# A change to a kernel

A Trainium2 kernel in Tile. Each change is traced through the code before it is run; then its result is given, and at the end why.

## The inputs

From the reference program:

~~~python
D_MODEL = 1024
BATCH = 1
SEQ = 1024
DEPTH = 2
CHUNK = 64
D_MIX = D_MODEL
D_RET = D_MIX // 2
D_SB = D_MIX - D_RET
RET_HEADS = 4
RET_HEAD_DIM = D_RET // RET_HEADS
SB_HEADS = 8
SB_HEAD_DIM = D_SB // SB_HEADS
Q_BLOCK = 128
ROPE_BASE = 10000.0
EPS = 1e-6
ADA_SCALE = 0.2
SPLIT_SIZES = [D_RET] * 4 + [D_SB] * 4
D_IN = sum(SPLIT_SIZES)
kernel_name = "hybrid_retention_stickbreaking_block"
_drawn_inputs = setup_inputs
def setup_inputs(seed: int = 0) -> dict:
    key = jax.random.key(seed)
    ks = jax.random.split(key, 8)
    f32 = jnp.float32
    x = jax.random.normal(ks[0], (BATCH, SEQ, D_MODEL), f32)
    c = jax.random.normal(ks[1], (BATCH, D_MODEL), f32)
    norm_g = 1.0 + 0.02 * jax.random.normal(ks[2], (DEPTH, D_MODEL), f32)
    w_ada = jax.random.normal(ks[3], (DEPTH, D_MODEL, 3 * D_MODEL), f32) * (ADA_SCALE * D_MODEL ** -0.5)
    b_ada = 0.02 * jax.random.normal(ks[4], (DEPTH, 3 * D_MODEL), f32)
    w_in = jax.random.normal(ks[5], (DEPTH, D_MODEL, D_IN), f32) * (D_MODEL ** -0.5)
    w_out = jax.random.normal(ks[6], (DEPTH, D_MIX, D_MODEL), f32) * (D_MIX ** -0.5)
    final_g = 1.0 + 0.02 * jax.random.normal(ks[7], (D_MODEL,), f32)
    return {"x": x, "c": c, "norm_g": norm_g, "w_ada": w_ada, "b_ada": b_ada,
            "w_in": w_in, "w_out": w_out, "final_g": final_g}
def setup_inputs(seed=0):
    import zlib
    import numpy as np
    out = dict(_drawn_inputs(seed))
    spreads = {}
    factors = {'norm_g': 8.0, 'b_ada': 3.616, 'final_g': 2.861}
    for name, (base, spread) in spreads.items():
        noise = np.random.default_rng([zlib.crc32(name.encode()), seed]).standard_normal(out[name].shape)
        drawn = base * np.exp(spread * noise) if base else spread * noise
        out[name] = __import__('jax').numpy.asarray(drawn.astype(out[name].dtype))
    for name, factor in factors.items():
        out[name] = (out[name] * factor).astype(out[name].dtype)
    return out
~~~

## The kernel

This version passes the check below.

~~~python
import math
from contextlib import ExitStack
import numpy as np
import concourse.bass as bass
import concourse.tile as tile
from concourse import mybir
from concourse._compat import with_exitstack
from concourse.masks import make_identity
F16 = mybir.dt.float16
BF16 = mybir.dt.bfloat16
F32 = mybir.dt.float32
AF = mybir.ActivationFunctionType
ALU = mybir.AluOpType
PSUM = bass.MemoryType.PSUM
DRAM = bass.MemoryType.DRAM
P = 128
S = 1024
D = 1024
DEPTH = 2
NK = D // P
NT = S // P
CH = 512
EPS = 1e-6
WS = 256.0
HS = 1.0
DS = 1.0 / (WS * HS)
AS = 256.0
def retention_constants():
    f = np.float32
    lg = np.log1p(-(f(2.0) ** (f(-5.0) - np.arange(4, dtype=f)))).astype(f)
    i = np.arange(P, dtype=f)
    m, c = i[:, None], i[None, :]
    same = (i[:, None] // 64) == (i[None, :] // 64)
    later = (c // 64) > (m // 64)
    scale = f(P ** -0.5)
    mask = np.zeros((P, 4, P), f)
    qdec = np.exp((i[:, None] + f(1.0)) * lg[None, :]).astype(np.float64)
    for h in range(4):
        dec = np.exp((np.abs(c - m) - (c + 1)).astype(np.float64) * lg[h])
        mask[:, h] = np.where(same | later, dec * np.exp((m - 127.0) * lg[h]), 0.0)
    kdec = (np.exp((f(127.0) - i)[:, None] * lg[None, :]) * scale).astype(f)
    bdec = [float(np.exp(f(P) * lg[h])) for h in range(4)]
    cols = np.concatenate([kdec * f(DS), EPS / qdec ** 2], 1).astype(f)
    return mask, cols, bdec
def rotary_constants():
    f = np.float32
    inv = (f(10000.0) ** (-np.arange(64, dtype=f) / f(64))).astype(f)
    ang = (np.arange(S, dtype=f)[:, None] * inv[None, :]).astype(f)
    cs = np.stack([np.cos(ang.astype(np.float64)), np.sin(ang.astype(np.float64))]) * DS
    return np.ascontiguousarray(
        cs.astype(f).reshape(2, NT, P, 64).transpose(2, 1, 0, 3)
    )
def diagonal_mask():
    i = np.arange(P)
    return np.where(i[None, :] < i[:, None], 0.0, -1e30).astype(np.float32)
MASK, COLS, BDEC = retention_constants()
class Engine:
    def __init__(self, flow, kind, real):
        self.flow, self.kind, self.real = flow, kind, real
    def __getattr__(self, name):
        real = getattr(self.real, name)
        def run(*args, **kw):
            ins_ = real(*args, **kw)
            outs = [kw.get("out", args[0] if args else None)]
            ins = [a for a in (*args[0 if "out" in kw else 1:], *(v for k, v in kw.items() if k != "out"))
                   if isinstance(a, bass.AP)]
            outs += [kw["accum_out"]] if "accum_out" in kw else []
            self.flow.note(self.kind, name, outs, ins)
            self.flow.log.append((ins_, self.kind, self.flow.st_, self.flow.clock[self.kind], outs[0].tensor.name))
        return run
class Flow:
    def __init__(self):
        self.clock = dict(pe=0.0, act=0.0, dve=0.0, pool=0.0, dma=0.0)
        self.streams = []
        self.done = {}
        self.ready = {}
        self.used = {}
        self.rings = {}
        self.big = set()
        self.bank = {}
        self.log = []
        self.end = 0.0
        self.n = 0
    def ring(self, tile, tag, bufs):
        r = self.rings.setdefault(tag, [])
        if len(r) >= bufs:
            self.used[tile.tensor.name] = self.used.get(r[-bufs], 0.0)
        r.append(tile.tensor.name)
        return tile
    def price(self, kind, name, outs, ins):
        n = outs[0].free_size()
        if kind == "pe":
            passes = 4 if ins[0].dtype == F32 else 1
            if name == "transpose":
                return 109 if passes == 4 else 64
            return max(n / 2.4, 30) * passes * (0.6 if outs[0].shape[0] == 64 else 1) + 2
        if kind == "act":
            scales = sum(1 for a in ins[1:] if a.free_size() == 1)
            return n / 1.2 + (51 if ins[0].space == PSUM else 93) + 93 * scales
        if kind == "dve":
            n = max([n] + [a.free_size() for a in ins])
            return (n + 65) / 0.96
        if kind == "pool":
            return (464 if name == "tensor_tensor" else 156) if n == 1 else 93 + 2.53 * n
        return outs[0].free_nbytes() * 128 / 360 + 50
    def part(self, a):
        name = a.tensor.name
        return (name, a.offset) if name in self.big else name
    def note(self, kind, name, outs, ins):
        t = self.clock[kind]
        for a in ins:
            t = max(t, self.ready.get(self.part(a), 0.0))
        for a in outs:
            t = max(t, self.used.get(a.tensor.name, 0.0))
        for a in (*ins, *outs):
            if a.space == PSUM:
                t = max([t] + [e + 60 for k, e in self.bank.get(a.tensor.name, {}).items() if k != kind])
        if kind == "dma":
            t = max(t, self.clock["pe"])
        e = t + self.price(kind, name, outs, ins)
        self.clock[kind] = e
        self.st_ = t
        for a in (*ins, *outs):
            if a.space == PSUM:
                self.bank.setdefault(a.tensor.name, {})[kind] = e
            if a.tensor.name not in self.big:
                self.used[a.tensor.name] = max(self.used.get(a.tensor.name, 0.0), e)
        e += 1900 if kind == "dma" else 60
        for a in outs:
            self.ready[self.part(a)] = max(self.ready.get(self.part(a), 0.0), e)
        self.end = e
    def mark(self, key):
        self.done[key] = self.end
    def spawn(self, rank, gen, needs=(), room=None, eng=None):
        self.n += 1
        self.streams.append([rank, self.n, gen, needs, room, eng, self.clock["pe"]])
    def at(self, s):
        rank, n, gen, needs, room, eng, t = s
        if room is not None and not room():
            return None
        for k in needs:
            if isinstance(k, bass.AP):
                t = max(t, self.ready[self.part(k)])
            elif k in self.done:
                t = max(t, self.done[k])
            else:
                return None
        if eng is not None:
            t = max(t, self.clock[eng] - 300)
        return t
    def run(self):
        while self.streams:
            can = [(t, s) for t, s in ((self.at(s), s) for s in self.streams) if t is not None]
            if not can:
                raise RuntimeError("no stream can go on: " + "; ".join(
                    f"{s[2].__name__} {[k for k in s[3] if isinstance(k, tuple)]}" for s in self.streams))
            ready = [s for t, s in can if t <= self.clock["pe"]]
            if ready:
                s = min(ready, key=lambda s: s[:2])
            else:
                t, s = min(can, key=lambda c: (c[0], c[1][0], c[1][1]))
                for m_ in self.streams:
                    if m_[0] == MAIN:
                        why = str([k[:2] if isinstance(k, tuple) else k.tensor.name for k in m_[3] if (self.done.get(k, 1e12) if isinstance(k, tuple) else self.ready[self.part(k)]) > self.clock["pe"]]) + (" room" if m_[4] is not None and not m_[4]() else "") + getattr(m_[2].gi_yieldfrom, "__name__", "")
                        self.why = getattr(self, "why", {}); self.why[why] = self.why.get(why, 0) + t - self.clock["pe"]
                self.clock["pe"] = t
            try:
                r = next(s[2])
            except StopIteration:
                self.streams.remove(s)
                continue
            r = r if isinstance(r, tuple) else (r,)
            s[3:6] = (*r, *((), None, None)[len(r):])
class Room:
    def __init__(self, n):
        self.n = n
    def has(self, n=1):
        return lambda: self.n >= n
DRAIN, FEED, RETAIN, NORM, ATTEND, ADAPT, MAIN = range(7)
@with_exitstack
def trunk(ctx: ExitStack, tc, x, c, norm_g, w_ada, b_ada, w_in, w_out, final_g,
          rot, rmask, rcols, dmask, out):
    nc = tc.nc
    flow = Flow()
    pe, act, dve, pool, sp = (Engine(flow, k, e) for k, e in (
        ("pe", nc.tensor), ("act", nc.scalar), ("dve", nc.vector), ("pool", nc.gpsimd), ("dma", nc.sync)))
    const = ctx.enter_context(tc.tile_pool(name="const", bufs=1))
    big = ctx.enter_context(tc.tile_pool(name="big", bufs=1))
    wk = ctx.enter_context(tc.tile_pool(name="wk", bufs=2))
    ps = ctx.enter_context(tc.tile_pool(name="ps", bufs=2, space=PSUM))
    dram = ctx.enter_context(tc.tile_pool(name="dram", bufs=1, space=DRAM))
    ctx.enter_context(tc.manual_schedule())
    N4 = 6
    room4, roomq, roomv, rooms = Room(N4), Room(2), Room(2), Room(2)
    roomr, roomw, rooma = Room(2), Room(2), Room(1)
    roomat, roomst, roomt, roomrot = Room(4), Room(3), Room(4), Room(2)
    def f4(name):
        return flow.ring(wk.tile([P, 1024], F32, tag="f4", bufs=N4, name=name), "f4", N4)
    def f2(name, tag="f2", bufs=4):
        return flow.ring(wk.tile([P, 512], F32, tag=tag, bufs=bufs, name=name), tag, bufs)
    def bank(name, tag="g", bufs=5):
        return flow.ring(ps.tile([P, 512], F32, tag=tag, bufs=bufs, name=name), tag, bufs)
    def apart(tile):
        flow.big.add(tile.tensor.name)
        return tile
    ident = const.tile([P, P], F32, name="ident")
    make_identity(nc, ident)
    identb = const.tile([P, P], BF16, name="identb")
    dve.tensor_copy(identb, ident)
    ones = const.tile([P, P], F32, name="ones")
    pool.memset(ones, 1.0)
    nhalf = const.tile([P, 1], F32, name="nhalf")
    pool.memset(nhalf, -0.5)
    x_v = x.rearrange("o (b p) d -> (o b) p d", p=P)
    out_v = out.rearrange("o (b p) d -> (o b) p d", p=P)
    x1 = dram.tile([NT, P, D], F32, name="x1")
    x2 = dram.tile([NT, P, D], F32, name="x2")
    c_sb = const.tile([P, NK], F32, name="c_sb")
    sp.dma_start(out=c_sb, in_=c.rearrange("o (p k) -> (o p) k", k=NK))
    rows = const.tile([64, P], F32, name="rows")
    sp.dma_start(out=rows[0:48], in_=b_ada.rearrange("l (r q) -> (l r) q", q=P))
    sp.dma_start(out=rows[48:64], in_=norm_g.rearrange("l (r q) -> (l r) q", q=P))
    c_act = const.tile([P, NK], F32, name="c_act")
    act.activation(c_act, c_sb, AF.Sigmoid)
    dve.tensor_mul(c_act, c_act, c_sb)
    bg = const.tile([P, 64], F32, name="bg")
    bgp = bank("bgp")
    pe.transpose(bgp[:, :64], rows, ident[:64, :64])
    dve.tensor_copy(bg, bgp[:, :64])
    rcols_sb = const.tile([P, 8], F32, name="rcols_sb")
    dmask_sb = const.tile([P, P], BF16, name="dmask_sb")
    def load_constants():
        d32 = f2("d32")
        sp.dma_start(out=d32[:, :P], in_=dmask)
        dve.tensor_copy(dmask_sb, d32[:, :P])
        sp.dma_start(out=rcols_sb, in_=rcols)
    shs = [const.tile([P, NK], F32, name=f"sh{l}") for l in range(DEPTH)]
    s1s = [const.tile([P, NK], F32, name=f"s1{l}") for l in range(DEPTH)]
    gates = {}
    def staged(srcs, use, ahead=2):
        sts = []
        for k in range(len(srcs)):
            while len(sts) < min(k + ahead + 1, len(srcs)):
                if len(sts) > k and not roomst.n:
                    break
                yield (), roomst.has()
                roomst.n -= 1
                st = f2("wst", "wst", 3)
                src = srcs[len(sts)]
                dst = st if len(src.shape) == 2 else st.rearrange("p (s q) -> p s q", s=4)
                sp.dma_start(out=dst, in_=src)
                sts.append(st)
            yield [sts[k]], None, "dve"
            yield from use(k, sts[k])
            roomst.n += 1
    def ada_half(l, third, hf):
        acc = f2("acc", "ada", 1)
        src = w_ada[l].rearrange("(p k) f -> p k f", k=NK)
        f0 = third * D + hf * 512
        def use(k, st):
            if k == 0:
                dve.tensor_scalar(acc, st, c_act[:, 0:1], None, op0=ALU.mult)
            else:
                dve.scalar_tensor_tensor(out=acc, in0=st, scalar=c_act[:, k:k + 1], in1=acc,
                                         op0=ALU.mult, op1=ALU.add)
            yield ()
        yield from staged([src[:, k, f0:f0 + 512] for k in range(NK)], use)
        yield [acc]
        return acc
    def modulation(l):
        for third, m in ((1, s1s[l]), (0, shs[l])):
            for hf in range(2):
                acc = yield from ada_half(l, third, hf)
                pt = bank("pm")
                for k in range(4):
                    pe.matmul(pt[:, k:k + 1], acc[:, k * P:(k + 1) * P], ones[:, 0:1],
                              start=True, stop=True)
                c0 = l * 24 + third * 8 + hf * 4
                dve.tensor_add(m[:, hf * 4:hf * 4 + 4], pt[:, :4], bg[:, c0:c0 + 4])
            if third == 1:
                dve.tensor_scalar(m, m, 1.0, HS, op0=ALU.add, op1=ALU.mult)
                dve.tensor_mul(m, m, bg[:, 48 + l * 8:48 + l * 8 + 8])
            else:
                dve.tensor_scalar(m, m, HS, None, op0=ALU.mult)
        flow.mark(("mod", l))
    def gate_rows(l):
        gate = wk.tile([P, D], F32, tag="gate", bufs=1, name="gate")
        sp.dma_start(out=gate, in_=b_ada[l:l + 1, 2 * D:3 * D].broadcast_to([P, D]))
        for hf in range(2):
            acc = yield from ada_half(l, 2, hf)
            pt = bank("pg")
            pe.matmul(pt, ones, acc, start=True, stop=True)
            gs = gate[:, hf * 512:(hf + 1) * 512]
            dve.tensor_add(gs, pt, gs)
        gates[l] = gate
        flow.mark(("gate", l))
    def adapt(l):
        yield from gate_rows(l)
        if l + 1 < DEPTH:
            yield from modulation(l + 1)
    def rstd_of(xt, junk):
        ss = wk.tile([P, 1], F32, tag="ss", bufs=4, name="ss")
        act.activation(junk, xt, AF.Square, accum_out=ss)
        ms = wk.tile([P, 1], F32, tag="ms", bufs=4, name="ms")
        pool.tensor_scalar(ms, ss, 1.0 / D, EPS, op0=ALU.mult, op1=ALU.add)
        r = wk.tile([P, 1], F32, tag="rs", bufs=4, name="rs")
        pool.tensor_tensor(out=r, in0=ms, in1=nhalf[:, 0:1], op=ALU.pow)
        return r
    def normalised(xt):
        xn = f4("xn")
        r = rstd_of(xt, xn)
        yield [r]
        act.mul(xn, xt, r[:, 0:1])
        return xn
    H = {}
    def h_chunk(l, ch, xns):
        if ch == 0:
            H[l] = (apart(big.tile([P, NK, S], F16, tag="hh", name="hh")),
                    apart(big.tile([P, NK, S], F16, tag="hl", name="hl")))
        hh, hl = H[l]
        for k in range(NK):
            yield xns, roomt.has(), "dve"
            roomt.n -= 1
            pt = bank("pht")
            for j in range(4):
                pe.transpose(pt[:, j * P:(j + 1) * P], xns[j][:, k * P:(k + 1) * P], ident)
            h32 = f2("h32")
            dve.tensor_scalar(h32, pt, s1s[l][:, k:k + 1], shs[l][:, k:k + 1],
                              op0=ALU.mult, op1=ALU.add)
            sl = slice(ch * CH, (ch + 1) * CH)
            flow.spawn(DRAIN, h_parts(l, ch, k, sl, h32), [h32])
        room4.n += 4
    def h_parts(l, ch, k, sl, h32):
        hh, hl = H[l]
        act.copy(hh[:, k, sl], h32)
        yield [hh[:, k, sl]]
        dve.tensor_sub(hl[:, k, sl], h32, hh[:, k, sl])
        flow.mark(("h", l, ch, k))
        roomt.n += 1
    W = {}
    def feed():
        for g, pieces in groups:
            yield (), roomw.has()
            roomw.n -= 1
            wh = apart(wk.tile([P, NK, 512], F16, tag="wh", bufs=2, name="wh"))
            wl = apart(wk.tile([P, NK, 512], F16, tag="wl", bufs=2, name="wl"))
            W[g] = (wh, wl)
            def use(k, st):
                act.mul(wh[:, k], st, WS)
                yield [wh[:, k]], None, "dve"
                dve.scalar_tensor_tensor(out=wl[:, k], in0=st, scalar=WS, in1=wh[:, k],
                                         op0=ALU.mult, op1=ALU.subtract)
                flow.mark(("w", g, k))
            yield from staged([pieces(k) for k in range(NK)], use)
    def in_pieces(l, first, off):
        src = w_in[l].rearrange("(k p) (s q) -> k p s q", p=P, s=8)
        return lambda k: src[k][:, first:first + 4, off:off + P]
    def out_pieces(l, hf):
        src = w_out[l].rearrange("(k p) f -> k p f", p=P)
        return lambda k: src[k][:, hf * 512:(hf + 1) * 512]
    groups = []
    for l in range(DEPTH):
        for i in range(4):
            groups.append((("P", l, i), in_pieces(l, 4, i * P)))
            groups.append((("R", l, i), in_pieces(l, 0, i * P)))
        for hf in range(2):
            groups.append((("O", l, hf), out_pieces(l, hf)))
    def three(acc, ah, al, bh, bl, keys):
        for k in range(NK):
            yield keys(k)
            pe.matmul(acc, ah(k), bh(k), start=(k == 0), stop=False)
            pe.matmul(acc, ah(k), bl(k), start=False, stop=False)
            pe.matmul(acc, al(k), bh(k), start=False, stop=(k == NK - 1))
    Y = {}
    Q = {}
    def stick_project(l, p):
        hh, hl = H[l]
        g = ("P", l, p)
        yield [("w", g, 0)], lambda: roomq.n >= 1 and roomv.n
        roomq.n -= 1
        roomv.n -= 1
        wh, wl = W[g]
        q2 = [apart(wk.tile([P, S], F16, tag="q2", bufs=4, name=f"q2{j}")) for j in range(2)]
        k2 = [apart(wk.tile([P, 2, S], F16, tag="k2", bufs=4, name=f"k2{j}")) for j in range(2)]
        vh = [apart(wk.tile([P, 4, P], F16, tag="vh", bufs=4, name=f"vh{j}")) for j in range(2)]
        vl = [apart(wk.tile([P, 4, P], F16, tag="vl", bufs=4, name=f"vl{j}")) for j in range(2)]
        sgs = [None, None]
        Q[l, p] = q2, k2, vh, vl, sgs
        def project(col, ch):
            acc = bank("acc", "pj", 2)
            cs = slice(col * P, (col + 1) * P)
            ts = slice(ch * CH, (ch + 1) * CH)
            yield from three(acc, lambda k: wh[:, k, cs], lambda k: wl[:, k, cs],
                             lambda k: hh[:, k, ts], lambda k: hl[:, k, ts],
                             lambda k: [("w", g, k), ("h", l, ch, k)])
            return acc
        def queries(col, ch, acc):
            ts = slice(ch * CH, (ch + 1) * CH)
            fl = wk.tile([P, 2, CH], F16, tag="fl", bufs=1, name="fl")
            act.mul(fl[:, 0], acc, DS)
            yield [fl]
            dve.scalar_tensor_tensor(out=fl[:, 1], in0=acc, scalar=DS, in1=fl[:, 0],
                                     op0=ALU.mult, op1=ALU.subtract)
            yield [fl]
            for j in range(2):
                rows_j = slice(64 * j, 64 * j + 64)
                for up in range(2):
                    rows_u = slice(64 * up, 64 * up + 64)
                    if col == 0:
                        sp.dma_start(out=q2[j][rows_u, ts], in_=fl[rows_j, up])
                    else:
                        sp.dma_start(out=k2[j][rows_u, :, ts], in_=fl[rows_j])
            flow.mark(("qk"[col], l, p, ch))
        def values(ch, acc):
            v32 = f2("v32", "v32", 2)
            act.mul(v32, acc, DS)
            yield [v32]
            pt = bank("pvt")
            for j in range(4):
                pe.transpose(pt[:, j * P:(j + 1) * P], v32[:, j * P:(j + 1) * P], ident)
            pv = pt.rearrange("p (j e) -> p j e", j=4)
            yield [pt]
            act.copy(vh[ch], pv)
            yield [vh[ch]]
            dve.tensor_sub(vl[ch], pv, vh[ch])
            flow.mark(("v", l, p, ch))
        def gates_of(ch, acc):
            yield (), roomt.has()
            roomt.n -= 1
            sig = f2("sig")
            act.activation(sig, acc, AF.Sigmoid, scale=DS)
            sg = wk.tile([P, CH], F32, tag="sgs", bufs=2, name="sg")
            yield [sig]
            dve.scalar_tensor_tensor(out=sg, in0=acc, scalar=DS, in1=sig, op0=ALU.mult, op1=ALU.mult)
            sgs[ch] = sg
            roomt.n += 1
            flow.mark(("sg", l, p, ch))
        for ch in range(2):
            for col in range(3):
                acc = yield from project(col, ch)
                flow.spawn(DRAIN, values(ch, acc) if col == 2 else queries(col, ch, acc), [acc])
            if ch == 0:
                flow.spawn(ATTEND, attend(l, p))
        for ch in range(2):
            acc = yield from project(3, ch)
            yield (), rooms.has()
            rooms.n -= 1
            flow.spawn(DRAIN, gates_of(ch, acc), [acc])
        roomw.n += 1
    def attend(l, p):
        yield (), rooma.has()
        rooma.n -= 1
        at = {}
        for b in range(NT):
            for j in range(2):
                ch = b // 4
                need = [(o, l, p, i) for i in range(ch + 1) for o in "qk"]
                yield need, room4.has(2)
                room4.n -= 2
                flow.spawn(ATTEND, head_block(l, p, b, j, at))
            if b == 0:
                flow.spawn(ATTEND, weigh(l, p, at))
    def head_block(l, p, b, j, at):
        q2, k2 = Q[l, p][:2]
        n = (b + 1) * P
        beta = f4("beta")
        keep = f4("keep")
        for s0 in range(0, n, 512):
            w = min(512, n - s0)
            z = bank("z")
            qb = q2[j][:, b * P:(b + 1) * P]
            pe.matmul(z[:, :w], qb, k2[j][:, 0, s0:s0 + w], start=True, stop=False)
            if s0 + w == n:
                pe.matmul(z[:, w - P:w], identb, dmask_sb, start=False, stop=False)
            pe.matmul(z[:, :w], qb, k2[j][:, 1, s0:s0 + w], start=False, stop=True)
            yield [z]
            act.activation(keep[:, s0:s0 + w], z[:, :w], AF.Sigmoid, scale=-0.125)
            act.activation(beta[:, s0:s0 + w], z[:, :w], AF.Sigmoid, scale=0.125)
            if s0 + w < n:
                yield (), None, "act"
        if b == NT - 1:
            roomq.n += 0.5
        yield [keep], None, "dve"
        kr = keep[:, :n][:, ::-1]
        dve.tensor_tensor_scan(out=kr, data0=kr, data1=kr, initial=1.0,
                               op0=ALU.mult, op1=ALU.bypass)
        yield [keep, beta], None, "dve"
        dve.scalar_tensor_tensor(out=beta[:, :n - 1], in0=beta[:, :n - 1], scalar=AS,
                                 in1=keep[:, 1:n], op0=ALU.mult, op1=ALU.mult)
        room4.n += 1
        keys = [("tr", l, p, *((b, 0) if j else (b - 1, 1)))] if b + j else []
        nt = (b + 4) // 4
        yield [beta, *keys], roomat.has(nt), "dve"
        roomat.n -= nt
        flow.mark(("tr", l, p, b, j))
        parts = []
        for g0 in range(0, b + 1, 4):
            m = min(4, b + 1 - g0)
            pt = bank("pat")
            for i in range(m):
                pe.transpose(pt[:, i * P:(i + 1) * P],
                             beta[:, (g0 + i) * P:(g0 + i + 1) * P], ident)
            ah = wk.tile([P, 512], F16, tag="ah", bufs=4, name="ah")
            al = wk.tile([P, 512], F16, tag="al", bufs=4, name="al")
            parts.append((ah, al))
            yield [pt]
            act.copy(ah[:, :m * P], pt[:, :m * P])
            yield [ah], None, "dve"
            dve.tensor_sub(al[:, :m * P], pt[:, :m * P], ah[:, :m * P])
        room4.n += 1
        at[b, j] = parts
        flow.mark(("at", l, p, b, j))
    def weigh(l, p, at):
        vh, vl, sgs = Q[l, p][2:]
        yh, yl = Y[l]
        for b in range(NT):
            yield [("at", l, p, b, 0), ("at", l, p, b, 1), ("v", l, p, b // 4)]
            if b % 4 == 0:
                av = bank("av", "av", 1)
            os = slice((b % 4) * P, (b % 4 + 1) * P)
            for sb in range(b + 1):
                i = slice((sb % 4) * P, (sb % 4 + 1) * P)
                for r in range(3):
                    for j in range(2):
                        ah, al = at[b, j][sb // 4]
                        v = (vh, vh, vl)[r]
                        a = (ah, al, ah)[r]
                        pe.matmul(av[64 * j:64 * j + 64, os], v[sb // 4][:, sb % 4, 64 * j:64 * j + 64],
                                  a[:, i], start=(sb == 0 and r == 0), stop=(sb == b and r == 2))
            roomat.n += 2 * ((b + 4) // 4)
            if b % 4 == 3:
                ch = b // 4
                if ch == 1:
                    roomv.n += 1
                yield [av, ("sg", l, p, ch)], roomt.has()
                roomt.n -= 1
                ts = slice(ch * CH, (ch + 1) * CH)
                y32 = f2("y32")
                dve.scalar_tensor_tensor(out=y32, in0=av, scalar=1.0 / AS, in1=sgs[ch],
                                         op0=ALU.mult, op1=ALU.mult)
                rooms.n += 1
                yield [y32]
                act.copy(yh[:, 4 + p, ts], y32)
                yield [yh[:, 4 + p, ts]]
                dve.tensor_sub(yl[:, 4 + p, ts], y32, yh[:, 4 + p, ts])
                roomt.n += 1
                flow.mark(("ys", l, p, ch))
        rooma.n += 1
    def retention_project(l, h):
        hh, hl = H[l]
        g = ("R", l, h)
        yield [("w", g, 0)]
        wh, wl = W[g]
        state = [None]
        mask = wk.tile([P, P], F32, tag="rmask", name="mask")
        sp.dma_start(out=mask, in_=rmask[:, h])
        for b in range(NT):
            ts = slice(b * P, (b + 1) * P)
            yield (), roomrot.has()
            roomrot.n -= 1
            turn = wk.tile([P, 2, 64], F32, tag="rot", bufs=2, name="turn")
            sp.dma_start(out=turn, in_=rot[:, b])
            acc = bank("acc", "pj", 2)
            yield from three(acc, lambda k: hh[:, k, ts], lambda k: hl[:, k, ts],
                             lambda k: wh[:, k], lambda k: wl[:, k],
                             lambda k: [("w", g, k), ("h", l, b // 4, k)])
            yield (), roomr.has()
            roomr.n -= 1
            flow.spawn(DRAIN, retain(l, h, b, acc, state, turn, mask), [acc, turn])
        roomw.n += 1
    def retain(l, h, b, acc, state, turn, mask):
        yh, yl = Y[l]
        ts = slice(b * P, (b + 1) * P)
        qk = acc[:, 0:256].rearrange("p (a f) -> p a f", a=4)
        gs = wk.tile([P, P], F32, tag="rg", bufs=2, name="rg")
        act.activation(gs, acc[:, 384:512], AF.Sigmoid, scale=DS)
        vd = wk.tile([P, P], F32, tag="rvd", name="rvd")
        act.mul(vd, acc[:, 256:384], rcols_sb[:, h:h + 1])
        yield [vd]
        t1 = wk.tile([P, 4, 64], F32, tag="rt1", bufs=1, name="t1")
        t2 = wk.tile([P, 4, 64], F32, tag="rt2", bufs=1, name="t2")
        cos = turn[:, 0:1, :].broadcast_to([P, 4, 64])
        sin = turn[:, 1:2, :].broadcast_to([P, 4, 64])
        dve.tensor_tensor(out=t1, in0=qk, in1=cos, op=ALU.mult)
        dve.tensor_tensor(out=t2, in0=qk, in1=sin, op=ALU.mult)
        roomrot.n += 1
        dve.scalar_tensor_tensor(out=gs, in0=acc[:, 384:512], scalar=DS, in1=gs,
                                 op0=ALU.mult, op1=ALU.mult)
        rk = wk.tile([P, 4, 64], F32, tag="rk", name="rk")
        pool.tensor_tensor(out=rk[:, 0::2], in0=t1[:, 0::2], in1=t2[:, 1::2], op=ALU.subtract)
        pool.tensor_tensor(out=rk[:, 1::2], in0=t1[:, 1::2], in1=t2[:, 0::2], op=ALU.add)
        rk_f = rk.rearrange("p a f -> p (a f)")
        yield [rk, vd]
        pt = bank("pqk")
        pe.transpose(pt[:, 0:P], rk_f[:, 0:P], ident)
        pe.transpose(pt[:, P:2 * P], rk_f[:, P:], ident)
        qkT = wk.tile([P, 2 * P], F32, tag="rqkT", name="rqkT")
        yield [pt]
        act.copy(qkT, pt[:, :2 * P])
        old = state[0]
        if b < NT - 1:
            pkv = bank("psc")
            pe.matmul(pkv[:, 0:P], rk_f[:, P:], vd, start=True, stop=True)
            new = wk.tile([P, P], F32, tag="rst", bufs=3, name="rst")
            yield [pkv]
            if b == 0:
                dve.tensor_copy(new, pkv[:, 0:P])
            else:
                dve.scalar_tensor_tensor(out=new, in0=old, scalar=BDEC[h], in1=pkv[:, 0:P],
                                         op0=ALU.mult, op1=ALU.add)
            state[0] = new
        yield [qkT]
        psc = bank("psc")
        pe.matmul(psc[:, 0:P], qkT[:, P:], qkT[:, 0:P], start=True, stop=True)
        sm = wk.tile([P, P], F32, tag="rsm", name="rsm")
        yield [psc]
        dve.tensor_mul(sm, psc[:, 0:P], mask)
        yield [sm] + ([old] if b else [])
        po = bank("po")
        if b > 0:
            pe.matmul(po[:, 0:P], qkT[:, 0:P], old, start=True, stop=False)
        pe.matmul(po[:, 0:P], sm, vd, start=(b == 0), stop=True)
        yield [po]
        st = wk.tile([P, 6], F32, tag="rbs", name="rbs")
        dve.bn_stats(out=st, in_=po[:, 0:P])
        mv = wk.tile([P, 2], F32, tag="rmv", name="rmv")
        dve.bn_aggr(out=mv, in_=st)
        ve = wk.tile([P, 1], F32, tag="rve", name="rve")
        pool.tensor_tensor(out=ve, in0=mv[:, 1:2], in1=rcols_sb[:, 4 + h:5 + h], op=ALU.add)
        rs = wk.tile([P, 1], F32, tag="rrs", name="rrs")
        pool.tensor_tensor(out=rs, in0=ve, in1=nhalf[:, 0:1], op=ALU.pow)
        y0 = wk.tile([P, P], F32, tag="ry0", name="ry0")
        dve.scalar_tensor_tensor(out=y0, in0=po[:, 0:P], scalar=mv[:, 0:1], in1=gs,
                                 op0=ALU.subtract, op1=ALU.mult)
        yield [rs, y0]
        act.mul(y0, y0, rs[:, 0:1])
        yield [y0]
        py = bank("py")
        pe.transpose(py[:, 0:P], y0, ident)
        yield [py]
        act.copy(yh[:, h, ts], py[:, 0:P])
        yield [yh[:, h, ts]]
        dve.tensor_sub(yl[:, h, ts], py[:, 0:P], yh[:, h, ts])
        flow.mark(("yr", l, h, b))
        roomr.n += 1
    def out_project(l, hf, xres, xnew, fg):
        yh, yl = Y[l]
        last = l == DEPTH - 1
        g = ("O", l, hf)
        fs = slice(hf * 512, (hf + 1) * 512)
        yield [("w", g, 0)]
        wh, wl = W[g]
        for t in range(NT):
            ts = slice(t * P, (t + 1) * P)
            if hf:
                yield (), room4.has(2)
                room4.n -= 2
                xt = f4("xt")
                sp.dma_start(out=xt[:, 0:512], in_=xnew[t][:, 0:512])
                sp.dma_start(out=xt[:, 512:], in_=xres[t][:, fs])
                xs = xt[:, 512:]
            else:
                xs = f2("xh", "v32", 2)
                sp.dma_start(out=xs, in_=xres[t][:, fs])
            acc = bank("acc", "pj", 2)
            yield from three(acc, lambda k: yh[:, k, ts], lambda k: yl[:, k, ts],
                             lambda k: wh[:, k], lambda k: wl[:, k],
                             lambda k: [("w", g, k), ("gate", l),
                                        ("yr", l, k, t) if k < 4 else ("ys", l, k - 4, t // 4)])
            flow.spawn(DRAIN, residual(l, hf, t, acc, xs, xt if hf else None, xnew, fg), [acc, xs])
        roomw.n += 1
    def residual(l, hf, t, acc, xs, xt, xnew, fg):
        fs = slice(hf * 512, (hf + 1) * 512)
        yield (), roomt.has()
        up = f2("up")
        dve.scalar_tensor_tensor(out=up, in0=acc, scalar=1.0 / WS, in1=gates[l][:, fs],
                                 op0=ALU.mult, op1=ALU.mult)
        dve.tensor_add(xs, xs, up)
        yield [xs]
        if hf == 0 or l + 1 < DEPTH:
            sp.dma_start(out=xnew[t][:, fs], in_=xs)
        if hf:
            flow.spawn(NORM, finish(l, t, xt, fg), [xt])
    xns = {}
    def finish(l, t, xt, fg):
        if l + 1 < DEPTH:
            xns[t] = yield from normalised(xt)
            room4.n += 1
            if t % 4 == 3:
                flow.spawn(NORM, h_chunk(l + 1, t // 4, [xns[t - 3 + j] for j in range(4)]),
                           [("mod", l + 1)])
        else:
            xn = f4("xn")
            r = rstd_of(xt, xn)
            yield [r]
            dve.scalar_tensor_tensor(out=xn, in0=xt, scalar=r[:, 0:1], in1=fg,
                                     op0=ALU.mult, op1=ALU.mult)
            room4.n += 2
            sp.dma_start(out=out_v[t], in_=xn)
    def layers():
        xres = x_v
        for l in range(DEPTH):
            last = l == DEPTH - 1
            Y[l] = (apart(big.tile([P, NK, S], F16, tag="yh", name="yh")),
                    apart(big.tile([P, NK, S], F16, tag="yl", name="yl")))
            yield [("h", l, 0, 0)]
            for i in range(4):
                yield from stick_project(l, i)
                if i == 0:
                    flow.spawn(ADAPT, adapt(l))
                yield from retention_project(l, i)
            fg = None
            if last:
                yield (), room4.has()
                room4.n -= 1
                fg = f4("fg")
                sp.dma_start(out=fg, in_=final_g.rearrange("(o d) -> o d", o=1).broadcast_to([P, D]))
            xnew = (x1, x2)[l]
            for hf in range(2):
                yield from out_project(l, hf, xres, xnew, fg)
            xres = xnew
    def start():
        for t in range(NT):
            yield (), room4.has(2)
            room4.n -= 2
            xt = f4("xt")
            sp.dma_start(out=xt, in_=x_v[t])
            yield [xt]
            xns[t] = yield from normalised(xt)
            room4.n += 1
            if t % 4 == 3:
                if t == 3:
                    yield from modulation(0)
                    flow.spawn(FEED, feed())
                yield from h_chunk(0, t // 4, [xns[t - 3 + j] for j in range(4)])
            if t == 3:
                load_constants()
    flow.spawn(NORM, start())
    flow.spawn(MAIN, layers())
    try:
        flow.run()
        import builtins; builtins.FLOW = flow
        print("model", flow.clock, {k: round(v / 1000, 1) for k, v in sorted(flow.why.items(), key=lambda x: -x[1])})
    except RuntimeError:
        print({k: v.n for k, v in dict(r4=room4, q=roomq, v=roomv, s=rooms, r=roomr, w=roomw, a=rooma, at=roomat, st=roomst).items()}, list(flow.done)[-5:])
        raise
_INS = ["x", "c", "norm_g", "w_ada", "b_ada", "w_in", "w_out", "final_g"]
def kernel(**inputs):
    import concourse.bacc as bacc
    from concourse.bass_utils import run_bass_kernel_spmd
    nc = bacc.Bacc("TRN2", target_bir_lowering=False, num_devices=1)
    arrays, args = {}, []
    consts = {"rot": rotary_constants(), "rmask": MASK, "rcols": COLS,
              "dmask": diagonal_mask()}
    for name in [*_INS, *consts]:
        a = np.ascontiguousarray(inputs[name] if name in inputs else consts[name])
        arrays[f"in_{name}_dram"] = a
        args.append(nc.dram_tensor(f"in_{name}_dram", a.shape, mybir.dt.from_np(a.dtype),
                                   kind="ExternalInput").ap())
    args.append(nc.dram_tensor("out_0_dram", (1, S, D), F32, kind="ExternalOutput").ap())
    with tile.TileContext(nc) as tc:
        trunk(tc, *args)
    r = run_bass_kernel_spmd(nc, [arrays], core_ids=[0])
    return r.results[0]["out_0_dram"]
~~~

## The check

Each version is built for the chip and then run in the instruction-level simulator with its race detector on. The run must end, and the outputs must be finite and agree with the reference within bounds. A version can fail by a data race, a semaphore race, a deadlock, NaN or inf, wrong values, a read of memory that it has not written, or a refusal by the build. The simulator fills memory that was never written with NaN and refuses most reads of bytes that still belong to an earlier tile. Tile gives a tile its slot at its first write; tiles of one tag take their slots in the order in which the code first writes them, while other ready work may be reordered; a deadlock over slots is found when the kernel is built.

## Change 1, to the kernel above

~~~diff
--- before.py
+++ after.py
@@ -22,8 +22,7 @@
 CH = 512
 EPS = 1e-6
 WS = 256.0
-HS = 1.0
-DS = 1.0 / (WS * HS)
+DS = 1.0 / WS
 AS = 256.0
 def retention_constants():
     f = np.float32
@@ -193,7 +192,7 @@
     N4 = 6
     room4, roomq, roomv, rooms = Room(N4), Room(2), Room(2), Room(2)
     roomr, roomw, rooma = Room(2), Room(2), Room(1)
-    roomat, roomst, roomt, roomrot = Room(4), Room(3), Room(4), Room(2)
+    roomat, roomst, roomt, roomrot, roomsl = Room(4), Room(3), Room(4), Room(2), Room(2)
     def f4(name):
         return flow.ring(wk.tile([P, 1024], F32, tag="f4", bufs=N4, name=name), "f4", N4)
     def f2(name, tag="f2", bufs=4):
@@ -227,6 +226,9 @@
     bgp = bank("bgp")
     pe.transpose(bgp[:, :64], rows, ident[:64, :64])
     dve.tensor_copy(bg, bgp[:, :64])
+    for l in range(DEPTH):
+        b1 = bg[:, l * 24 + 8:l * 24 + 16]
+        dve.tensor_scalar(b1, b1, 1.0, None, op0=ALU.add)
     rcols_sb = const.tile([P, 8], F32, name="rcols_sb")
     dmask_sb = const.tile([P, P], BF16, name="dmask_sb")
     def load_constants():
@@ -278,11 +280,9 @@
                 c0 = l * 24 + third * 8 + hf * 4
                 dve.tensor_add(m[:, hf * 4:hf * 4 + 4], pt[:, :4], bg[:, c0:c0 + 4])
             if third == 1:
-                dve.tensor_scalar(m, m, 1.0, HS, op0=ALU.add, op1=ALU.mult)
                 dve.tensor_mul(m, m, bg[:, 48 + l * 8:48 + l * 8 + 8])
-            else:
-                dve.tensor_scalar(m, m, HS, None, op0=ALU.mult)
-        flow.mark(("mod", l))
+        for k in range(NK):
+            flow.mark(("mod", l, k))
     def gate_rows(l):
         gate = wk.tile([P, D], F32, tag="gate", bufs=1, name="gate")
         sp.dma_start(out=gate, in_=b_ada[l:l + 1, 2 * D:3 * D].broadcast_to([P, D]))
@@ -294,6 +294,32 @@
             dve.tensor_add(gs, pt, gs)
         gates[l] = gate
         flow.mark(("gate", l))
+    def first_slice(i, scale, shift):
+        acc = f2("acc", "ada", 1)[:, 0:256]
+        for r in range(NK):
+            yield [scale], None, "dve"
+            if r == 0:
+                dve.tensor_scalar(acc, scale[:, r], c_act[:, 0:1], None, op0=ALU.mult)
+            else:
+                dve.scalar_tensor_tensor(out=acc, in0=scale[:, r], scalar=c_act[:, r:r + 1], in1=acc,
+                                         op0=ALU.mult, op1=ALU.add)
+        yield [acc, shift]
+        pt = bank("pm")
+        for k in range(2):
+            ks = slice(k * P, (k + 1) * P)
+            pe.matmul(pt[:, k:k + 1], acc[:, ks], ones[:, 0:1], start=True, stop=True)
+            for r in range(NK):
+                pe.matmul(pt[:, 2 + k:3 + k], shift[:, r, ks], c_act[:, r:r + 1],
+                          start=(r == 0), stop=(r == NK - 1))
+        two = slice(2 * i, 2 * i + 2)
+        s1, sh = s1s[0][:, two], shs[0][:, two]
+        yield [pt]
+        dve.tensor_add(s1, pt[:, 0:2], bg[:, 8:16][:, two])
+        dve.tensor_mul(s1, s1, bg[:, 48:56][:, two])
+        dve.tensor_add(sh, pt[:, 2:4], bg[:, 0:8][:, two])
+        for k in range(2):
+            flow.mark(("mod", 0, 2 * i + k))
+        roomsl.n += 1
     def adapt(l):
         yield from gate_rows(l)
         if l + 1 < DEPTH:
@@ -319,7 +345,7 @@
                     apart(big.tile([P, NK, S], F16, tag="hl", name="hl")))
         hh, hl = H[l]
         for k in range(NK):
-            yield xns, roomt.has(), "dve"
+            yield [*xns, ("mod", l, k)], roomt.has(), "dve"
             roomt.n -= 1
             pt = bank("pht")
             for j in range(4):
@@ -339,7 +365,7 @@
         roomt.n += 1
     W = {}
     def feed():
-        for g, pieces in groups:
+        for g, pieces in groups[1:]:
             yield (), roomw.has()
             roomw.n -= 1
             wh = apart(wk.tile([P, NK, 512], F16, tag="wh", bufs=2, name="wh"))
@@ -435,17 +461,40 @@
             sgs[ch] = sg
             roomt.n += 1
             flow.mark(("sg", l, p, ch))
-        for ch in range(2):
+        def drain(col, ch, acc):
+            f = (lambda: queries(col, ch, acc), lambda: queries(col, ch, acc),
+                 lambda: values(ch, acc), lambda: gates_of(ch, acc))[col]
+            flow.spawn(DRAIN, f(), [acc])
+        def begin():
+            accs = [bank("acc", "pj", 2), bank("acc", "pj", 2), bank("acc"), bank("acc")]
+            ts = slice(0, CH)
+            for k in range(NK):
+                yield [("w", g, k), ("h", l, 0, k)]
+                for col, acc in enumerate(accs):
+                    cs = slice(col * P, (col + 1) * P)
+                    pe.matmul(acc, wh[:, k, cs], hh[:, k, ts], start=(k == 0), stop=False)
+                    pe.matmul(acc, wh[:, k, cs], hl[:, k, ts], start=False, stop=False)
+                    pe.matmul(acc, wl[:, k, cs], hh[:, k, ts], start=False, stop=(k == NK - 1))
+                    if col < 3:
+                        yield ()
+            yield (), rooms.has()
+            rooms.n -= 1
+            for col, acc in enumerate(accs):
+                drain(col, 0, acc)
+        if p == 0:
+            yield from begin()
+            flow.spawn(ATTEND, attend(l, p))
+        for ch in range(p == 0, 2):
             for col in range(3):
                 acc = yield from project(col, ch)
-                flow.spawn(DRAIN, values(ch, acc) if col == 2 else queries(col, ch, acc), [acc])
-            if ch == 0:
+                drain(col, ch, acc)
+            if p and ch == 0:
                 flow.spawn(ATTEND, attend(l, p))
-        for ch in range(2):
+        for ch in range(p == 0, 2):
             acc = yield from project(3, ch)
             yield (), rooms.has()
             rooms.n -= 1
-            flow.spawn(DRAIN, gates_of(ch, acc), [acc])
+            drain(3, ch, acc)
         roomw.n += 1
     def attend(l, p):
         yield (), rooma.has()
@@ -687,8 +736,7 @@
             xns[t] = yield from normalised(xt)
             room4.n += 1
             if t % 4 == 3:
-                flow.spawn(NORM, h_chunk(l + 1, t // 4, [xns[t - 3 + j] for j in range(4)]),
-                           [("mod", l + 1)])
+                flow.spawn(NORM, h_chunk(l + 1, t // 4, [xns[t - 3 + j] for j in range(4)]))
         else:
             xn = f4("xn")
             r = rstd_of(xt, xn)
@@ -719,22 +767,54 @@
             for hf in range(2):
                 yield from out_project(l, hf, xres, xnew, fg)
             xres = xnew
+    def first_norm(t, xt):
+        xns[t] = yield from normalised(xt)
+        room4.n += 1
+        if t % 4 == 3:
+            flow.spawn(NORM, h_chunk(0, t // 4, [xns[t - 3 + j] for j in range(4)]))
+    def first_weights(k, st):
+        wh, wl = W[groups[0][0]]
+        act.mul(wh[:, k], st, WS)
+        yield [wh[:, k]], None, "dve"
+        dve.scalar_tensor_tensor(out=wl[:, k], in0=st, scalar=WS, in1=wh[:, k],
+                                 op0=ALU.mult, op1=ALU.subtract)
+        flow.mark(("w", groups[0][0], k))
+        roomst.n += 1
     def start():
-        for t in range(NT):
+        for t in range(4):
+            room4.n -= 1
+            xt = f4("xt")
+            sp.dma_start(out=xt, in_=x_v[t])
+            flow.spawn(NORM, first_norm(t, xt), [xt], room4.has())
+        src = w_ada[0].rearrange("(p k) f -> p k f", k=NK)
+        roomw.n -= 1
+        g, pieces = groups[0]
+        W[g] = [apart(wk.tile([P, NK, 512], F16, tag=t, bufs=2, name=t)) for t in ("wh", "wl")]
+        both = [big.tile([P, 2, NK, 256], F32, tag=t, name="ada") for t in ("yh", "yl")]
+        for i in range(4):
+            yield (), roomsl.has()
+            roomsl.n -= 1
+            halves = []
+            for j in range(2):
+                st = both[j][:, i % 2]
+                f0 = (1 - j) * D + i * 256
+                sp.dma_start(out=st, in_=src[:, :, f0:f0 + 256])
+                halves.append(st)
+            flow.spawn(FEED, first_slice(i, *halves), halves)
+            for k in (2 * i, 2 * i + 1):
+                yield (), roomst.has()
+                roomst.n -= 1
+                st = f2("wst", "wst", 3)
+                sp.dma_start(out=st.rearrange("p (s q) -> p s q", s=4), in_=pieces(k))
+                flow.spawn(FEED, first_weights(k, st), [st])
+        load_constants()
+        for t in range(4, NT):
             yield (), room4.has(2)
             room4.n -= 2
             xt = f4("xt")
             sp.dma_start(out=xt, in_=x_v[t])
-            yield [xt]
-            xns[t] = yield from normalised(xt)
-            room4.n += 1
-            if t % 4 == 3:
-                if t == 3:
-                    yield from modulation(0)
-                    flow.spawn(FEED, feed())
-                yield from h_chunk(0, t // 4, [xns[t - 3 + j] for j in range(4)])
-            if t == 3:
-                load_constants()
+            flow.spawn(NORM, first_norm(t, xt), [xt])
+        flow.spawn(FEED, feed())
     flow.spawn(NORM, start())
     flow.spawn(MAIN, layers())
     try:
~~~

### Trace

**Step 1. The diff, in order.**
- `HS` is dropped, so `DS = 1.0 / WS`.
- `roomsl` = `Room(2)` is added.
- `bg` columns 8:16 and 32:40 get +1 in place.
- `modulation` loses the separate +1 and marks `("mod", l, k)`.
- `first_slice` is new: tag `ada` (one slot), one `g` bank, a `both` half.
- `h_chunk` waits per k on `mod`.
- `feed` skips group 0.
- `begin` opens four accumulations, two in `pj` banks and two in `g` banks, then spawns four drains.
- `finish` loses its `mod` need.
- `first_norm` and `first_weights` are new; `start` is rewritten over tags `f4`, `wst`, `wh`, `wl`, `yh`, `yl`.

**Step 2. Is the modulation arithmetic kept?** With `HS` equal to 1 the removed multiplies were identities. For l = 0 the scale biases are `bg[:, 8:16]`, for l = 1 `bg[:, 32:40]`, and the new add covers exactly those. `first_slice` reads `bg[:, 8:16][:, two]` for scale and `bg[:, 0:8][:, two]` for shift; `f0 = (1 - j) * D + i * 256` loads scale first. Values agree.

**Step 3. Do the groups in the `pm` bank clear each other?** k = 0 writes column 0 alone, then eight matmuls into column 2 that finish; k = 1 then starts column 1 and column 3. The Trainium skill's PSUM page says a first matmul clears bits over the bank, not data, and column 2 is already complete. No sum is lost. In `begin` the four open sums sit in four separate banks, so interleaving them is legal.

**Step 4. Bytes behind `both`.** `[P, 2, 8, 256]` F32 is 16384 bytes per partition, and `yh` as `[P, 8, 1024]` F16 is 16384 too. The first `yh` write follows `begin`, which needs `("h", l, 0, k)` for all eight k, hence all four slices. Tile orders the reuse.

**Step 5. `ada` with one slot and two slices.** `both` is not `apart`, so `flow.ready` holds one time per tile, and slice 1's DMA, emitted before slice 0 runs, postpones slice 0. Both start together. Ties go to the lower `n`, so slice 0's eight DVE operations come first. Slice 1's first write can then precede slice 0's matmuls in code. That write waits on PE matmuls that need only earlier work and DMAs, so no cycle follows by itself.

**Step 6. Is `room4` balanced?** Before, each t took `room4.n -= 2` (xt and xn), returned 1 after `normalised`, and `h_chunk` returned 4 for the four xn. Now the first loop takes `room4.n -= 1` for xt only. The spawn's `room4.has()` merely tests, and `normalised` calls `f4("xn")` with no decrement. `first_norm` still does `room4.n += 1`, and `h_chunk` still does `room4.n += 4`. Count: 6 - 4 + 4 = 6 while xn0..xn3 are live, and 10 after chunk 0. Tag `f4` has `N4 = 6` slots. For t = 4..7 the old balance holds, so the surplus of 4 stays.

**Step 7. What does the surplus admit in `start`?** After `load_constants()`, room4 reads 6, so `room4.has(2)` passes for t = 4, 5 and 6 at once (6, 4, 2, 0). Live `f4` tiles would be xn0..xn3 plus xt4, xt5, xt6: seven for six slots. xt6's DMA waits for an xn to be released, and xn4, first written by `act.activation(junk, xt, ...)` on ACT, comes behind it in the tag. Each xn is released only after the k = 7 transposes of `h_chunk` for chunk 0.

**Step 8. Is `first_norm(4)` emitted before chunk 0 ends?** Slice 3 is delivered before w6, w7, the constants and xt4, so by the model xt4 is ready about 3.4 µs after slice 3 (two 0.78 µs weights, about 0.3 µs of constants, 1.5 µs for xt4). `dve.tensor_copy(dmask_sb, d32[:, :P])` is emitted ahead of the last slices' DVE work and delays it. Then come about 2.7 µs of DVE and 2.2 µs of PE per slice before `("mod", 0, 6)`. Slices 2 and 3 share a ready time as in step 5, so k = 4..7 all come late. The ACT write of xn4 is therefore emitted before `h_chunk` reaches k = 7, probably before k = 4.

**Step 9. Does it close into a cycle?** `tc.manual_schedule()` points to engine queues kept in code order, and the PSUM page calls the ScalarE and VectorE queues strict FIFO. ACT stands at xn4. Behind it is `act.copy(hh[:, k, sl], h32)` for chunk 0; behind that on DVE is `dve.tensor_sub(hl[:, k, sl], ...)`, then slice 3's `dve.tensor_add(s1, ...)`. On PE, `begin`'s matmul for that k waits on the same `hh` and can stand before the transposes of k = 6 and 7. Those transposes are what free xn0..xn3. The cycle is ACT, then PE, then the `f4` slot, then ACT. If the builder moved other ready work past the blocked write, this instance could dissolve; how far it does so under a manual schedule is not printed.

**Step 10. Does the surplus matter later?** Yes. `attend` tests `room4.has(2)` with up to 10 credits, so five head blocks of two tiles may be opened over six slots. The fourth block's `keep` write on ACT may stand before an earlier block's second-chunk sigmoids, without which that block frees nothing.

**Step 11. The four drains of `begin`.** `queries` for columns 0 and 1 now start together on `fl` with `bufs=1`. The second `act.mul(fl[:, 0], ...)` waits for the first's DVE operation and DMAs, emitted later. Also, the next `project` takes a `pj` bank whose DVE reader is not yet emitted: PE waits, and a DVE operation fed by later PE transposes ahead of that reader would close another cycle. This is possible, not certain.

**Step 12. Remaining places.** `roomst` is taken per piece and returned in `first_weights`. `roomw` is taken once in `start` and returned by `stick_project`. `feed` skips group 0, whose tiles `start` creates under the same key. Dropping the need in `finish` is covered by `("mod", l, k)` in `h_chunk`.

**Step 13. Weighing.** Arithmetic, banks and bytes hold. The `f4` credit miscount is certain on the page and is met first, at xt6 and xn4; whether it locks rests on in-order queues, which the manual schedule suggests. The forecast is a deadlock over slots, found at build, with the drains of `begin` as a second candidate.

Verdict before the run: it deadlocks (chance of passing: 27 in 100).

### Result

The version deadlocked.

~~~text
DeadlockException: Deadlock detected!
Tile xt_317 (needed by I-318, InstDMACopy from kernel.py::62) is waiting for a slot of tag 'f4' of pool 'wk' (bufs=6); all of that tag's slots are held by xn_128, xn_135, xn_143, xn_151, xt_313, xt_315.
If the tiles on a line above must be live at the same time, raise bufs= for their tag or give some of them another tag.
  line 841, in kernel: with tile.TileContext(nc) as tc:
~~~

## Trying a fix

Steps 6 and 7 found this: `xn_128`, `xn_135`, `xn_143` and `xn_151` are the four uncharged `xn`, `xt_313` and `xt_315` are t = 4 and 5, and `xt_317` is t = 6 over `bufs=6`. `first_norm` must charge its own `xn` for t below 4.

~~~diff
--- before.py
+++ after.py
@@ -769,4 +769,6 @@
             xres = xnew
     def first_norm(t, xt):
+        if t < 4:
+            room4.n -= 1
         xns[t] = yield from normalised(xt)
         room4.n += 1
~~~

The charge follows the spawn's `room4.has()` test with no yield between, so two credits remain while `xn` of t = 0 to 3 live. Then t = 4 takes both, filling six slots, and t = 5 waits for `h_chunk`. The total returns to 6, which also bounds `attend`. The risk left is step 11: the two `queries` drains of `begin` share the one `fl` slot, and two `g` banks are held for long. Passing is somewhat likelier than not. Chance of passing: 62 in 100.

The patched version deadlocked.

~~~text
DeadlockException: Deadlock detected!
Tile fl_559 (needed by I-560, InstActivation from kernel.py::62) is waiting for a slot of tag 'fl' (without tag= or offset=, a tile's tag is its name) of pool 'wk' (bufs=1); all of that tag's slots are held by fl_557.
If the tiles on a line above must be live at the same time, raise bufs= for their tag or give some of them another tag.
  line 843, in kernel: with tile.TileContext(nc) as tc:
~~~

### A second try, on top of the first

The first fault is gone; one that it hid, the candidate of step 11, now shows. `fl_557` and `fl_559` are written by I-558 (likely) and I-560, the adjacent `act.mul` of `queries` for columns 0 and 1. `begin` spawns both drains at once, where `project` parted them by 24 matmuls. ACT therefore stops at `fl_559` until `fl_557` has had its DVE operation and its DMAs, all emitted later. Anything emitted ahead of those on their own queues that needs later ACT work closes a cycle; likely an `xt` DMA on SP, whose place in tag `f4` follows an `xn` on ACT. A repair can let each `fl` be written only after the previous one's last use is emitted. A room of one does that for all calls, without a second buffer's 2 KiB per partition or the DMA latency that waiting on a mark would add.

~~~diff
--- before.py
+++ after.py
@@ -192,5 +192,5 @@
     N4 = 6
     room4, roomq, roomv, rooms = Room(N4), Room(2), Room(2), Room(2)
-    roomr, roomw, rooma = Room(2), Room(2), Room(1)
+    roomr, roomw, rooma, roomfl = Room(2), Room(2), Room(1), Room(1)
     roomat, roomst, roomt, roomrot, roomsl = Room(4), Room(3), Room(4), Room(2), Room(2)
     def f4(name):
@@ -423,4 +423,6 @@
         def queries(col, ch, acc):
             ts = slice(ch * CH, (ch + 1) * CH)
+            yield (), roomfl.has()
+            roomfl.n -= 1
             fl = wk.tile([P, 2, CH], F16, tag="fl", bufs=1, name="fl")
             act.mul(fl[:, 0], acc, DS)
@@ -438,4 +440,5 @@
                         sp.dma_start(out=k2[j][rows_u, :, ts], in_=fl[rows_j])
             flow.mark(("qk"[col], l, p, ch))
+            roomfl.n += 1
         def values(ch, acc):
             v32 = f2("v32", "v32", 2)
~~~

Each wait for the `fl` slot now points only at instructions emitted earlier, so this slot can close no cycle over in-order queues. The test and the decrement have no yield between them, and the holder needs no other room, so it always returns its credit. The new risk is that column 1's `pj` bank is read later, and the next `project` on that bank may be emitted first; the two `g` banks of `begin` remain a further candidate. Passing is likelier than not. Chance of passing: 66 in 100.

The patched version passed the check.

The pass confirms that, with the credits mended, parting the two `fl` writes clears the second deadlock; it does not show that an `xt` DMA closed that circle. The version was not run on a chip. The patch cures the fault for the check: the one slot already ordered the buffers, and the room moves only emission, giving up the early emission of column 1's `act.mul`. In `load_constants`, `d32` still takes an `f2` slot without testing `roomt`.

## Why change 1 failed

Two rules decide the case, one for each of the build's slot messages. Where credits stand for the slots of a tag, as `room4` does for `f4`, each tile of that tag should be charged before it is opened, or more tiles may be opened than there are slots. In the kernel before change 1, `start` took two credits per t, and `yield from h_chunk` finished chunk 0 before t = 4. The change split that into a loader and a spawned stream, and the credit of the normalised tile was lost for the first four t.

The second rule: where engines keep code order, a write that waits for a slot should be emitted only after the last use of the slot's holder. Otherwise that last use may come to depend on work behind the waiting write. For `fl` nothing but timing kept this order: `project` finished one column well before the next, so the first drain was usually through before the second began. `begin` finishes all four columns together and spawns their drains in one go. A room whose credit returns after the last DMA states the order outright.

On a chip. The build stops while the instructions are being ordered, so no program exists and nothing reaches a chip.

The trace in hindsight. Step 6 decided the first fault, and step 7 named the refused tile exactly. Step 9's circle through ACT and PE is a likely one, not shown: the message lists only holders and the waiter, and step 8's emission order rests on model times.

Step 11's first doubt came true once the credits were right: the two `queries` drains met on the single `fl` slot. Which later work closed that circle was not shown. Its other doubt, over the `pj` bank of the next `project`, did not come true in the patched version.

The surplus in step 10 is gone in the patched version, whose credits stay at six; the later deadlock it feared was not run. The adjusted biases of step 2, the shared bank of step 3 and the reuse of the `yh` bytes in step 4 held in the patched version. The forecast of step 13 was right about the kind of failure and its order.

To carry over. When a change splits a loop that took slot credits for two tiles into a loader and a spawned stream, recount takes and returns per tile against the tag's slots, with the tiles still live at each admission test. When it starts together streams that used to be spaced by time, check each tag they share that has fewer slots than the tiles they may open: on in-order queues, a write that needs a held slot is safe if it is emitted after the last use of the slot's holder; otherwise, check that this last use depends on nothing behind the waiting write.
